# A change to a kernel

A Trainium2 kernel in raw Bass. Each change is traced through the code before it is run; then its result is given, and at the end why.

## The inputs

From the reference program:

~~~python
D_MODEL = 1024
BATCH = 1
SEQ = 512
DEPTH = 2
DEEPNORM_ALPHA = (2 * DEPTH) ** 0.25
DEEPNORM_BETA = (8 * DEPTH) ** -0.25
LN_EPS = 1e-5
ROPE_THETA = 500000.0
ROPE_FRACTION = 4
RWKV_HEAD_DIM = 64
RWKV_DIM = D_MODEL // 2
RWKV_HEADS = RWKV_DIM // RWKV_HEAD_DIM
DECAY_LORA = max(32, int(round(1.8 * D_MODEL ** 0.5 / 32)) * 32)
ICLR_LORA = max(32, int(round(1.8 * D_MODEL ** 0.5 / 32)) * 32)
GATE_LORA = max(32, int(round(0.6 * D_MODEL ** 0.8 / 32)) * 32)
RWKV_GN_EPS = 64e-5
RWKV_PROJ_COLS = 3 * RWKV_DIM + DECAY_LORA + ICLR_LORA + GATE_LORA
MOBA_HEAD_DIM = 128
MOBA_WIDTH = D_MODEL - RWKV_DIM
MOBA_HEADS = MOBA_WIDTH // MOBA_HEAD_DIM
MOBA_BLOCK = 256
MOBA_TOPK = 3
MOBA_Q_CHUNK = 16
AB_IN_COLS = RWKV_PROJ_COLS + 3 * MOBA_WIDTH
AB_OUT_COLS = RWKV_DIM + MOBA_WIDTH
DIL_PAIRS = ((128, 1), (512, 4), (2048, 16))
DIL_GROUPS = len(DIL_PAIRS)
DIL_HEAD_DIM = 128
DIL_HEADS = D_MODEL // DIL_HEAD_DIM
C_WIDTH = DIL_HEADS * DIL_HEAD_DIM
def setup_inputs(seed=0):
    out = dict(first_inputs(seed))
    for name, value in second_inputs(seed + 1).items():
        if name != "x":
            out[name + "_2"] = value
    return out
def setup_inputs(seed=0):
    import zlib
    import numpy as np
    out = dict(_drawn_inputs(seed))
    spreads = {}
    factors = {'ab_w_up': 8.0,
     'ab_a0': 6.435,
     'ab_k_k': 156.455,
     'ab_k_a': 8.0,
     'ab_lnx_g': 8.0,
     'ab_lnx_b': 8.0,
     's5_lambda_re_2': 200.0,
     'mix_gain_2': 3.59,
     'ln_mix_post_2': 3.131,
     'ln_ffn_pre_2': 3.376,
     'ln_ffn_post_2': 48.163,
     's5_lambda_im_2': 24.221,
     's5_b_re_2': 33.704,
     's5_b_im_2': 34.184,
     's5_c_re_2': 34.68,
     's5_c_im_2': 33.864,
     's5_log_dt_2': 24.345}
    for name, (base, spread) in spreads.items():
        noise = np.random.default_rng([zlib.crc32(name.encode()), seed]).standard_normal(out[name].shape)
        drawn = base * np.exp(spread * noise) if base else spread * noise
        out[name] = jnp.asarray(drawn.astype(out[name].dtype))
    for name, factor in factors.items():
        out[name] = (out[name] * factor).astype(out[name].dtype)
    return out
~~~

## The kernel

This version passes the check below. Parts that the changes do not touch are left out, as marked.

~~~python
from collections import namedtuple
from contextlib import ExitStack
import numpy as np
import concourse.bass as bass
from concourse import mybir
F32 = mybir.dt.float32
F32R = mybir.dt.float32r
BF16 = mybir.dt.bfloat16
ALU = mybir.AluOpType
ACT = mybir.ActivationFunctionType
AX = mybir.AxisListType
P = 128
# ... lines 13 to 21 left out
NCH = T // C
# ... lines 23 to 31 left out
CONST_COLS = {"ident": P, "ones": P, "blk": P, "chunk": T, "lmask": 7 * C, "sel": 4 * P, "tile_mean": P, "mean": P,
              "ropec": T, "ropes": T, "rmask": 4 * C, "lmaskt": 6 * C, "eye32": 32, "quarter": 8}
MASK_COLS = {"identb": P, "prev": P, "causal": P, "mod4": P, "prev4": P, "causal4": P, "spare": 640}
def offsets(cols):
    at, out = 0, {}
# ... lines 37 to 40 left out
CONST_AT, CONST_N = offsets(CONST_COLS)
# ... lines 42 to 77 left out
    both = lambda m: np.concatenate([m, m], 0)
# ... lines 79 to 98 left out
class Core:
    def __init__(self, nc, io, ctx):
# ... lines 101 to 113 left out
        at, size = at_of("W"), KT * P * 4
# ... lines 115 to 119 left out
        self.banks = ctx.enter_context(nc.psum_tensor("banks", [P, 8, T], F32))
        self.psum = [self.banks[:, i, :] for i in range(8)]
# ... lines 122 to 135 left out
    def const(self, name, rows=slice(None)):
        a, b = CONST_AT[name]
        return self.consts[rows, a:b]
# ... lines 139 to 161 left out
    def __init__(self, core, name, at=None, end=None):
        core.stage += 1
        self.core, self.nc, self.tag = core, core.nc, f"{name}{core.stage}_"
        self.ctx = ExitStack()
        self.own, self.cleared = [], []
        self.at, self.end = at_of("S") if at is None else at, end_of("W") if end is None else end
# ... lines 168 to 178 left out
        at, self.at = self.at, self.at + (n + 31) // 32 * 32
        assert self.at <= self.end, (self.tag, name, self.at - self.end)
        return self.nc.alloc_sbuf_tensor_at(self.tag + name, shape, dt, offset=at)
    def placed(self, name, shape, at, dt=F32):
# ... lines 183 to 189 left out
        self.cleared, self.core.to_clear = self.core.to_clear, []
# ... lines 191 to 207 left out
def inv_root(act, out, src, sem, bias=0.0, scale=1.0):
    done(act, act.activation(out, src, ACT.Ln, bias=bias, scale=scale), sem)
# ... lines 210 to 220 left out
class Plain(Evac):
    def __init__(self, Z, off=0):
        self.Z, self.off = Z, off
    def act(self, act, core, b, i):
        act.activation(self.Z[:, b + self.off, :], core.bank(i), ACT.Copy).then_inc(core.freed(i), 1)
# ... lines 226 to 247 left out
    def __init__(self, hh, hl, n, before=None):
        self.hh, self.hl, self.before = hh, hl, before
# ... lines 250 to 272 left out
class Gated(Evac):
    pair = 2
    def __init__(self, hh, hl, rms, before=None):
        self.hh, self.hl, self.rms, self.before = hh, hl, rms, before
# ... lines 277 to 281 left out
    def act(self, act, core, b, i):
# ... lines 283 to 289 left out
        act.activation(self.hh[:, m, :], self.prod[:], ACT.Copy).then_inc(self.s.hidden_hi, 1)
# ... lines 291 to 311 left out
class Shift(Evac):
    def __init__(self, Z, at, order, params_in, tiles):
        self.Z, self.at, self.order, self.params_in, self.tiles = Z, at, order, params_in, tiles
# ... lines 315 to 319 left out
    def act(self, act, core, b, i):
# ... lines 321 to 324 left out
        act.activation(self.tmp[b % 2][:, 1:T + 1], core.bank(i), ACT.Copy).then_inc(core.freed(i), 1)
# ... lines 326 to 340 left out
class MobaTiles(Evac):
    def __init__(self, Z, at):
        self.Z, self.at = Z, at
# ... lines 344 to 346 left out
    def act(self, act, core, b, i):
        h, r = divmod(b, 3)
        act.activation(self.Z[:, 15 + 4 * r + h, :], core.bank(i), ACT.Copy, scale=1.0 if r else P ** -0.5).then_inc(core.freed(i), 1)
    def dve(self, dve, core, b, i):
# ... lines 351 to 361 left out
        dve.tensor_tensor(self.cs[:], z, core.const("ropec", rows), ALU.mult).then_inc(self.s.turned, 1)
        dve.wait_ge(self.s.swapped, n + 1)
        dve.tensor_tensor(self.sn[:], self.sw[:], core.const("ropes", rows), ALU.mult).then_inc(self.s.turned, 1)
        dve.wait_ge(self.s.turned, 2 * n + 2)
        dve.tensor_tensor(z, self.cs[:], self.sn[:], ALU.add).then_inc(self.s.roped, 1)
class Moba:
    FROM = 3
    def __init__(self, core, st, Z, O, tiles, cast):
        self.core, self.Z, self.O, self.tiles, self.cast = core, Z, O, tiles, cast
        Y = core.Y
        self.prob, self.probt = Y[:, 0, :], Y[:, 1, :]
        self.vtok = [Y[:, 2 + i, :].rearrange("p (b k) -> p b k", k=P) for i in range(2)]
        self.nm, self.sum, self.inv = (Y[:, 7, 8 * i:8 * i + 1] for i in range(3))
        self.s = st.sems("vturned vtok_out scored negmax expd inverted prob_ready turned turned_out mixed mixed_out", "moba_")
# ... lines 376 to 378 left out
    def values(self, pe, h):
        core, s = self.core, self.s
        core.wait_left(pe, self.b0 + 3 * h + 2)
        if h:
            pe.wait_ge(s.vtok_out, h)
# ... lines 384 to 388 left out
        mm.then_inc(s.vturned, 1)
    def score(self, pe, i, h, qb):
        core, s = self.core, self.s
# ... lines 392 to 399 left out
    def turn(self, pe, i, h, qb):
        core, s = self.core, self.s
# ... lines 402 to 407 left out
    def mix(self, pe, i, h, qb):
        core, s = self.core, self.s
        if qb == 0:
            pe.wait_ge(s.vtok_out, h + 1)
# ... lines 412 to 428 left out
    def act(self, act, j):
        core, s = self.core, self.s
        if self.item(j - 2) and self.item(j - 2)[2] == NT - 1:
            i, h, qb = self.item(j - 2)
            act.wait_ge(s.mixed, i + 1)
            act.activation(self.O[:, 4 + h, :], core.psum[6], ACT.Copy).then_inc(s.mixed_out, 1)
        if self.item(j - 1):
# ... lines 436 to 440 left out
            act.activation(self.probt[:, 0:n], core.psum[4][:, 0:n], ACT.Copy).then_inc(s.turned_out, 1)
        if self.item(j):
            i, h, qb = self.item(j)
            if qb == 0:
                act.wait_ge(s.vturned, h + 1)
                if h >= 2:
                    act.wait_ge(s.mixed, 4 * h - 4)
                act.activation(self.vtok[h % 2], core.psum[5].rearrange("p (b k) -> p b k", k=P), ACT.Copy).then_inc(s.vtok_out, 1)
# ... lines 449 to 454 left out
        core, s = self.core, self.s
# ... lines 456 to 464 left out
class RwkvInputs:
    def __init__(self, core, st, Z, small, norm, gate, AR, elast, shift, moba):
        self.core, self.Z, self.shift, self.moba, self.norm = core, Z, shift, moba, norm[:]
# ... lines 468 to 482 left out
    def middle(self, pe, j):
        core, s = self.core, self.s
        if j == 19:
            pe.wait_ge(core.consts_in, 48)
            pe.wait_ge(self.shift.s.mixed, 1)
            pe.wait_ge(self.moba.s.vtok_out, 4)
            self.rate(pe, 0, 5)
        if j == 23:
            pe.wait_ge(s.decay, 4)
            for c in range(4):
                pe.wait_ge(s.squared, c + 1)
                pe.matmul(core.psum[3 + c], core.const("blk"), self.norm[:, c, :], start=True, stop=True).then_inc(s.kk_sum, 1)
        if j == 25:
            pe.wait_ge(s.clamped, 1)
            for c in range(4):
                pe.wait_ge(s.rk, c + 1)
                pe.matmul(core.psum[3 + c], core.const("blk"), self.rk[c], start=True, stop=True).then_inc(s.rk_sum, 1)
# ... lines 500 to 522 left out
    def act(self, act, j):
        core, s, Z = self.core, self.s, self.Z
# ... lines 525 to 552 left out
        if j == 26:
# ... lines 554 to 558 left out
            for c in range(4):
                act.wait_ge(s.gate_in, c + 1)
                act.activation(self.gate[:, c, :], core.bank(self.moba.b0 + 23 + c), ACT.Copy).then_inc(s.gate_out, 1)
    def dve(self, dve, j):
        core, s, k, a, kk = self.core, self.s, self.k, self.a, self.kk
        if 15 <= j < 19:
            c = j - 15
            dve.wait_ge(self.shift.s.mixed, 4 + c)
            dve.wait_ge(self.moba.s.vturned, c + 1)
# ... lines 568 to 579 left out
        if j == 22:
            dve.wait_ge(self.moba.s.mixed, 16)
            for c in range(4):
                dve.wait_ge(s.decay, c + 1)
                dve.tensor_tensor_scan(self.cum[:, c, :], core.const("chunk"), self.lw[:, c, :], 0.0, ALU.mult, ALU.add).then_inc(s.cum, 1)
        if j == 23:
            dve.wait_ge(s.kk_sum, 4)
            dve.tensor_scalar(self.norm, core.banks[:, 3:7, :], 1e-24, None, ALU.max).then_inc(s.clamped, 1)
# ... lines 588 to 616 left out
class Late:
    def __init__(self, core, st, tag):
        self.core = core
# ... lines 620 to 632 left out
    def pe(self, pe):
        core = self.core
        pe.wait_ge(self.summed, 3)
        pe.matmul(core.psum[MEAN_BANK], core.const("mean"), self.squares[:, 0, :], start=True, stop=True).then_inc(self.total, 1)
    def act(self, act):
        core = self.core
# ... lines 639 to 648 left out
class LayerNorm:
    shifts = True
    def __init__(self, core, st, tag, gain, bias, parts, rms=False, spill=None):
        self.core, self.gain, self.bias, self.spill = core, gain, bias, spill
# ... lines 653 to 672 left out
    def pe_shift(self, pe):
        core = self.core
        core.wait_left(pe, self.b0)
        pe.matmul(core.psum[SHIFT_BANK], core.const("tile_mean"), core.Y[:, 0, :], start=True, stop=True).then_inc(self.s.shift, 1)
# ... lines 677 to 682 left out
        core = self.core
# ... lines 684 to 687 left out
        core = self.core
# ... lines 689 to 711 left out
        core, s, Y = self.core, self.s, self.core.Y
# ... lines 713 to 726 left out
        core, s = self.core, self.s
# ... lines 728 to 735 left out
        core, s, Y, line = self.core, self.s, self.core.Y, self.core.line
# ... lines 737 to 746 left out
        core, s, line = self.core, self.s, self.core.line
# ... lines 748 to 795 left out
        core, s, Y, line = self.core, self.s, self.core.Y, self.core.line
# ... lines 797 to 859 left out
class RmsPost:
    shifts = False
    def __init__(self, core, st, tag, post, parts=None, pre=None, restored=None):
        self.core, self.post, self.pre, self.restored = core, post, pre, restored
# ... lines 864 to 875 left out
        core = self.core
# ... lines 877 to 893 left out
        core, s = self.core, self.s
# ... lines 895 to 901 left out
        core, s, line = self.core, self.s, self.core.line
# ... lines 903 to 907 left out
    def act_last(self, act, evac, whole):
        core, s, line = self.core, self.s, self.core.line
        def square(h):
            i, cols = self.b0 + KD - 1 + h, HALVES[h]
            if isinstance(evac, Plain):
                act.activation(core.Y[:, KD - 1, cols], core.bank(i)[:, cols], ACT.Copy).then_inc(core.freed(i), 1)
# ... lines 914 to 919 left out
        def high(i):
            k, cols = self.items[i]
            act.wait_ge(s.x, i + 1)
            act.activation(self.xh[:, k, cols], core.X[:, k, cols], ACT.Copy, scale=core.param(self.pre, k)).then_inc(self.src_hi, 1)
# ... lines 924 to 942 left out
        core, s, X, Y, line = self.core, self.s, self.core.X, self.core.Y, self.core.line
# ... lines 944 to 1003 left out
class Split:
    items = None
    late = None
    def __init__(self, st, src, parts, landed=None):
        self.src, self.landed = src, landed
# ... lines 1009 to 1011 left out
    def high(self, act, k):
        if self.landed:
            act.wait_ge(self.landed[k], 16)
        act.activation(self.xh[:, k, :], self.src[:, k, :], ACT.Copy).then_inc(self.src_hi, 1)
# ... lines 1016 to 1024 left out
class Begun:
# ... lines 1026 to 1028 left out
        self.src, self.begun, self.rest, self.last = src, begun, rest, last
# ... lines 1030 to 1032 left out
    def high(self, act, k):
        act.activation(self.xh[:, k, :], self.src[:, k, :], ACT.Copy).then_inc(self.src_hi, 1)
# ... lines 1035 to 1041 left out
        self.src_lo, self.before = lo, before
# ... lines 1043 to 1047 left out
    def __init__(self, core, st, tag, n_blocks, kts, segments, source, norm=None, beside=(), ring=GEMM_BANKS, ahead=()):
        self.core, self.source, self.norm, self.beside = core, source, norm, beside
# ... lines 1050 to 1070 left out
class Chain:
    def __init__(self, core, st, parts, aside=None, aside_at=8, split_before=False, split_on=False, begun=None, onward=None, entered=False):
        self.core, self.parts, self.aside, self.aside_at = core, parts, aside, aside_at
# ... lines 1074 to 1081 left out
        core = self.core
# ... lines 1083 to 1094 left out
        core, upto = self.core, min(self.splits + RAW, len(self.core.stream))
        for u in range(core.n_loaded, upto):
            self.load(sp, u)
        core.n_loaded = upto
    def high(self, act, u):
        core = self.core
        n = core.stream[u][1] * P
        more = sum(PIECES - 1 for p in core.in_pieces if p % RAW == u % RAW and p <= u)
        act.wait_ge(core.w_landed[u % RAW], 16 * (u // RAW + 1 + more))
        act.activation(core.w_hi[u % SLOTS][:, 0:n], core.raw[u % RAW][:, 0:n], ACT.Copy).then_inc(core.hi_ready, 1)
    def low(self, dve, u):
        core = self.core
# ... lines 1107 to 1111 left out
        core, first = self.core, self.parts[0].source
# ... lines 1113 to 1151 left out
        core, first = self.core, self.parts[0].source
# ... lines 1153 to 1208 left out
        core = self.core
# ... lines 1210 to 1253 left out
        core, (xh, xl) = self.core, self.onward
        u, bank = core.n_units, GEMM_BANKS[core.ring_at]
# ... lines 1256 to 1265 left out
    def in_halves(self, pe, part, j, before):
        core, src, u, i = self.core, part.source, part.u0 + j, j % part.U
        banks = core.bank(part.b0 + KD - 1), core.bank(part.b0 + KD)
# ... lines 1269 to 1290 left out
    def by_items(self, pe, part):
        core, src = self.core, part.source
        units = range(part.n_outer)
        banks = [core.bank(part.b0 + i) for i in units]
        for n, (k, cols) in enumerate(src.items):
# ... lines 1296 to 1308 left out
            for i in units:
                hi, lo = self.slot(part.u0 + i)
                mm = pe.matmul(banks[i][:, cols], hi[:, w], src.xl[:, k, cols], start=False, stop=last, skip_group_check=True)
# ... lines 1312 to 1314 left out
        core, part = self.core, self.parts[0]
        src, bank, w = part.source, core.bank(part.b0 + i), slice(k * P, (k + 1) * P)
# ... lines 1317 to 1326 left out
    def rest(self, pe, part):
        core, src = self.core, part.source
        units = range(part.n_outer)
        banks = [core.bank(part.b0 + i) for i in units]
        for k in src.rest:
            n, w = src.order.index(k), slice(k * P, (k + 1) * P)
            pe.wait_ge(src.src_hi, n + 1)
            for i in units:
                hi, lo = self.slot(part.u0 + i)
                pe.matmul(banks[i], hi[:, w], src.xh[:, k, :], start=False, stop=False)
                pe.matmul(banks[i], lo[:, w], src.xh[:, k, :], start=False, stop=False)
            pe.wait_ge(src.src_lo, n + 1)
            for i in units:
                hi, lo = self.slot(part.u0 + i)
                mm = pe.matmul(banks[i], hi[:, w], src.xl[:, k, :], start=False, stop=n == KD - 1)
                if n == KD - 1:
                    mm.then_inc(core.unit_used, 1)
    def outer(self, pe, part):
# ... lines 1345 to 1347 left out
        core, src = self.core, part.source
        units = range(part.n_outer)
        banks = [core.bank(part.b0 + i) for i in units]
        if part.u0 and isinstance(src, Split):
            keep_busy(core, pe, SHIFT_BANK, 3)
        for k in range(KD):
            w = slice(k * P, (k + 1) * P)
            for i in units:
# ... lines 1356 to 1361 left out
                pe.matmul(banks[i], hi[:, w], src.xh[:, k, :], start=k == 0, stop=False)
                pe.matmul(banks[i], lo[:, w], src.xh[:, k, :], start=False, stop=False)
# ... lines 1364 to 1367 left out
            for i in units:
                hi, lo = self.slot(part.u0 + i)
                mm = pe.matmul(banks[i], hi[:, w], src.xl[:, k, :], start=False, stop=k == KD - 1)
# ... lines 1371 to 1403 left out
def rwkv(core, st, Z, O, gate, AR, elast, chain, mixed):
    nc, Y = core.nc, core.Y
    half = lambda e: slice(64 * e, 64 * e + 64)
    timed = lambda c: half(c % 2)
    tokens = lambda ap: ap.rearrange("p c n t -> p (c n t)").rearrange("p (a n e t) -> p a n e t", a=2, n=NCH, e=2)
    tok_of = lambda ap, c, e, n: tokens(ap)[timed(c), c // 2, n, e]
# ... lines 1410 to 1412 left out
    groups = [(a, h) for a in range(2) for h in range(2)]
    of_head = lambda ap, c, e, n: ap[timed(c), c // 2, n // 4, e, n % 4]
# ... lines 1415 to 1427 left out
    at, rt = AR[:, :, :, 0, :], AR[:, :, :, 1, :]
# ... lines 1429 to 1437 left out
    PAIR_BANK, TOK_BANK = ((0, 1), (2, 3)), ((4, 5), (6, 7))
    Q_BANK, X_BANK, D_BANKS, XD_BANKS = (6, 7), (2, 3), (4, 5, 4, 5), (0, 1, 4, 5)
    SA_BANKS, H_BANKS, Y_BANKS = slice(0, 2), slice(2, 4), slice(4, 6)
    H_BANK, Y_BANK, VAR_BANK = (2, 3), (4, 5), 6
    TOK = [("b", 0), ("k", 0), ("a", 0), ("b", 1), ("k", 1), ("a", 1), ("v", 0), ("v", 1)]
    TOK_IN = {"b": bt, "k": kt, "a": at, "v": chunked(v)}
# ... lines 1444 to 1450 left out
        both = flat.rearrange("p (c n t) -> p c n t", n=2, t=C)
# ... lines 1452 to 1455 left out
    two_banks = lambda banks: core.banks[:, banks, 0:2 * C].rearrange("p b (q t) -> p q b t", t=C)
    def lvl(name, i):
        m = core.const(name)[:, i * C:(i + 1) * C]
# ... lines 1459 to 1463 left out
    ident = core.const("ident")
# ... lines 1465 to 1467 left out
    level0 = core.const("lmask")[:, 0:C].bitcast(mybir.dt.uint32).rearrange("p (o u t) -> p o u t", o=1, u=1).broadcast_to([P, 2, 4, C])
    MASKED = [3, 6, 8, 10, 13, 16, 18, 20]
    def scalar(act):
        for c in range(2):
            act.activation(bonus[:, c, :], core.psum[3 + c], ACT.Copy).then_inc(s.copied, 1)
        for a_, h in groups:
            act.activation(XT[:, a_, h], lvl("lmask", 6), ACT.Copy).then_inc(s.preset, 1)
        for i, (what, c) in enumerate(TOK):
# ... lines 1476 to 1478 left out
            act.activation(TOK_OUT[what][:, 2 * c:2 * c + 2], core.banks[:, TOK_BANKS[i % 2], :].rearrange("p b (n t) -> p b n t", t=C),
                           ACT.Copy).then_inc(s.tok_out, 1)
# ... lines 1481 to 1483 left out
        for c in range(4):
            act.activation(O[:, c, :], O[:, c, :], ACT.Identity, bias=core.param("gnb", c)).then_inc(s.shifted, 1)
            act.wait_ge(s.d_ready, c + 1)
            act.activation(Aak[:, groups[c][0], groups[c][1]], in_group(D_BANKS[c]), ACT.Copy).then_inc(s.d_out, 1)
        for c in range(4):
            act.wait_ge(s.xd_ready, c + 1)
            act.activation(Aak[:, groups[c][0], groups[c][1]], in_group(XD_BANKS[c]), ACT.Copy).then_inc(s.xd_out, 1)
        for k in source.begun:
            source.high(act, k)
        def answer(n):
            act.wait_ge(s.y_ready, n + 1)
            banks = H_BANKS if n == NCH - 1 else Y_BANKS
            act.activation(paired(at[:, :, n]), two_banks(banks), ACT.Copy).then_inc(s.y_out, 1)
# ... lines 1497 to 1513 left out
        for n in range(NCH):
# ... lines 1515 to 1518 left out
            for c in {2: (0,), 3: (1, 2, 3)}.get(n, ()):
                act.wait_ge(s.gated, c + 1)
                act.activation(gate[:, c, :], gate[:, c, :], ACT.Copy, scale=core.param("gng", c)).then_inc(s.gate_scaled, 1)
# ... lines 1522 to 1524 left out
    def vector(dve):
        dve.tensor_tensor(bonus[:, 2:4], core.banks[:, 5:7, :], v[:, 2:4], ALU.mult).then_inc(s.bonus_ready, 1)
        dve.scalar_tensor_tensor(centred[:], core.const("blk"), -1.0 / 64, ident, ALU.mult, ALU.add).then_inc(s.const_ready, 1)
        def products(p):
            return core.banks[:, PAIR_BANKS[p % 2], :].rearrange("p b (m u) -> p b m u", u=P)
        for a_ in range(2):
            for h in range(2):
                p, g = 4 * a_ + h, 2 * a_ + h
                pairs = products(p)
                dve.wait_ge(s.pairs, p + 1)
                dve.tensor_tensor(Nt[:, a_, h], pairs[:, :, :, 0:C], lvl("rmask", 0), ALU.mult).then_inc(s.masked, 1)
                dve.tensor_tensor(Arb[:, a_, h], pairs[:, :, :, C:P], lvl("rmask", 1), ALU.mult).then_inc(s.masked, 1)
                dve.wait_ge(s.preset, g + 1)
                dve.copy_predicated(XT[:, a_, h], level0, pairs[:, :, :, 0:C]).then_inc(s.masked, 1)
            if not a_:
                dve.wait_ge(s.copied, 2)
                dve.tensor_tensor(bonus[:, 0:2], bonus[:, 0:2], v[:, 0:2], ALU.mult).then_inc(s.bonus_ready, 1)
            dve.wait_ge(s.tok, tok_at("b", a_))
            for h in range(2):
                p = 4 * a_ + 2 + h
                pairs = products(p)
                dve.wait_ge(s.pairs, p + 1)
                dve.tensor_tensor(Aak[:, a_, h], pairs[:, :, :, 0:C], lvl("rmask", 2), ALU.mult).then_inc(s.masked, 1)
                dve.tensor_tensor(Ark[:, a_, h], pairs[:, :, :, C:P], lvl("rmask", 3), ALU.mult).then_inc(s.masked, 1)
            dve.wait_ge(s.tok, tok_at("k", a_))
            dve.wait_ge(s.masked, MASKED[4 * a_ + 1])
            for h in range(2):
                dve.transpose(rows(X[:, a_, h]), rows(XT[:, a_, h])).then_inc(s.x_first, 1)
        for i in range(3):
            chain.low(dve, u0 + i)
        for n in range(1, 22):
# ... lines 1556 to 1561 left out
            if n > 1:
                c = (n - 2) % 4
                view, g = in_group(X_BANK[c % 2]), groups[c]
# ... lines 1565 to 1572 left out
        def question(n):
# ... lines 1574 to 1577 left out
            asked = core.banks[:, pair, 2 * C * i:2 * C * i + 2 * C].rearrange("p b (q t) -> p q b t", t=C)
# ... lines 1579 to 1652 left out
    def tensor(pe):
        def pair(p, of, a_, h):
            banks = PAIR_BANK[p % 2]
# ... lines 1656 to 1659 left out
            for m in range(4):
                for b in range(2):
                    c, n = 2 * a_ + b, 4 * h + m
                    for e in range(2):
                        mm = pe.matmul(core.psum[banks[e]][timed(c), m * P:(m + 1) * P], of[half(e), c, n],
                                       AR[half(e), c, n].rearrange("p a t -> p (a t)"), start=True, stop=True)
            mm.then_inc(s.pairs, 1)
        def tok(i):
            what, a_ = TOK[i]
            banks, src = TOK_BANK[i % 2], TOK_IN[what]
            if i < 2:
                pe.wait_ge(s.copied, 2)
                pe.wait_ge(s.bonus_ready, 1)
            else:
                pe.wait_ge(s.tok_out, i - 1)
            if what == "v":
                pe.wait_ge(s.const_ready, 1)
# ... lines 1677 to 1684 stand in the diff
            pe.wait_ge(s.masked, MASKED[4 * a_ + 2 + h])
            pe.wait_ge(s.tok_out, tok_at("v", a_))
            if g > 1:
                pe.wait_ge(s.d_out, g - 1)
            for b, m, e in in_chunk:
                c, n = 2 * a_ + b, 4 * h + m
                mm = pe.matmul(core.psum[D_BANKS[g]][timed(c), of_bank(e, m)], of_head(Aak, c, e, n), tok_of(tokV, c, e, n), start=True, stop=True)
# ... lines 1692 to 1710 left out
        def level_products(n, g):
            last = n > 16
            a_, h = groups[g]
# ... lines 1714 to 1718 left out
            for b, m, e in in_chunk:
                rows_ = timed(b)
                q, xt = Q[rows_, g % 2, e, m], XT[rows_, a_, h, e, m]
# ... lines 1722 to 1724 left out
        for l in range(1, 6):
            for g in range(4):
                n += 1
                a_, h = groups[g]
# ... lines 1729 to 1735 left out
                for b, m, e in in_chunk:
                    rows_ = timed(b)
                    mm = pe.matmul(core.psum[Q_BANK[g % 2]][rows_, of_bank(e, m)], Nt[rows_, a_, h, e, m], X[rows_, a_, h, e, m], start=True, stop=True)
# ... lines 1739 to 1747 left out
        for g, (a_, h) in enumerate(groups):
            pe.wait_ge(s.x_sum, 17 + g)
            pe.wait_ge(s.d_out, 4)
            for b, m, e in in_chunk:
                rows_ = timed(b)
                mm = pe.matmul(core.psum[XD_BANKS[g]][rows_, of_bank(e, m)], XT[rows_, a_, h, e, m], Aak[rows_, a_, h, e, m], start=True, stop=True)
            mm.then_inc(s.xd_ready, 1)
        def asked(ns, banks):
            for i, n in enumerate(ns):
                for c, q, b, e in heads:
                    mm = pe.matmul(core.psum[banks[b]][half(e), (2 * i + q) * C:(2 * i + q + 1) * C], tok_of(tokA, c, e, n), of_head(XT, c, e, n),
                                   start=True, stop=True)
            mm.then_inc(s.a_ready, 1)
        def told(n):
            pe.wait_ge(s.a_out, n)
            pe.wait_ge(s.h_out, n)
            for c, q, b, e in heads:
                mm = pe.matmul(core.psum[e][timed(c), q * C:(q + 1) * C], at[half(e), c, n], states[half(e), n % 2, c], start=True, stop=True)
            mm.then_inc(s.sa_ready, 1)
        answers = lambda n, c, e: SAs[timed(c), n % 2, c - c % 2 + e] if n else of_head(Aak, c, e, 0)
# ... lines 1768 to 1794 left out
        def var(i):
# ... lines 1796 to 1800 left out
            pe.matmul(core.psum[VAR_BANK][:, 0:4 * C * n], core.const("blk"), rhs, start=True, stop=True).then_inc(s.var, 1)
# ... lines 1802 to 1857 left out
class GateRows:
    AT = 5
    def __init__(self, core, st, x):
        self.core, self.x = core, x
# ... lines 1862 to 1870 left out
        core, s, x, l = self.core, self.s, self.x, self.l
# ... lines 1872 to 1880 left out
    def dve(self, dve, j):
        core, s, x, l, cum, parts, mid = self.core, self.s, self.x, self.l, self.cum, self.parts, self.mid
# ... lines 1883 to 1885 left out
        if j == self.AT:
# ... lines 1887 to 1889 left out
            one = core.const("ones")[:, 0:1].broadcast_to([P, T])
# ... lines 1891 to 1906 left out
            dve.wait_ge(s.row, 7)
            dve.tensor_scalar(cum[h], x[ml], -1.0, None, ALU.mult).then_inc(s.low, 1)
            dve.wait_ge(s.row, 8)
            dve.tensor_copy(parts[h], l[f]).then_inc(s.split, 1)
# ... lines 1911 to 1917 stand in the diff
        self.vtok = [st.placed(f"fox_vtok{i}", [P, NT, P], LINE_AT(n)) for i, n in enumerate((SS2, SUM))]
        small = at + 2 * TILE
        self.nm, self.sum, self.inv = (st.placed("fox_" + n, [P, 1], small + 32 * i) for i, n in enumerate(("nm", "sum", "inv")))
        self.items = [(h, qb) for h in range(4) for qb in range(NT)]
        self.s = st.sems("vturned vtok_out scored negmax expd inverted prob_ready turned turned_out mixed mixed_out", "fox_")
    def item(self, j):
        return j - self.FROM
# ... lines 1925 to 1934 stand in the diff
        h, qb = self.items[i]
        rows, n = HALF_ROWS[h % 2], (qb + 1) * P
        out = core.psum[3][:, 0:n]
        selb = core.const("sel").bitcast(BF16).rearrange("p (h k two) -> p h k two", k=P, two=2)[:, :, :, 1]
        if i == 0:
# ... lines 1940 to 1944 left out
        pe.matmul(out, selb[0:96, h, :], self.gates.parts[0:96, 0:n], start=False, stop=False)
        pe.matmul(core.psum[3][:, n - P:n], core.mask("identb"), core.mask("causal"), start=False, stop=True).then_inc(s.scored, 1)
    def turn(self, pe, i):
        core, s = self.core, self.s
        h, qb = self.items[i]
# ... lines 1950 to 1956 stand in the diff
        mm.then_inc(s.turned, 1)
    def mix(self, pe, i):
        core, s = self.core, self.s
        h, qb = self.items[i]
        rows = HALF_ROWS[h % 2]
        pe.wait_ge(s.turned_out, i + 1)
        for b in range(qb + 1):
            mm = pe.matmul(core.psum[7][rows, 0:P], self.vtok[h // 2][:, b, rows], self.probt[:, b * P:(b + 1) * P], start=b == 0, stop=b == qb)
# ... lines 1965 to 1969 left out
    def answer(self, pe, j):
        i = self.item(j)
        if i == 0:
            self.transpose_values(pe, 0)
        if 1 <= i <= 16:
            self.turn(pe, i - 1)
        if i == 16:
# ... lines 1977 to 1992 stand in the diff
            if i > 1:
                act.wait_ge(s.mixed, i - 1)
            act.activation(self.probt[:, 0:(qb + 1) * P], core.psum[7][:, 0:(qb + 1) * P], ACT.Copy).then_inc(s.turned_out, 1)
        if 0 <= i < 16:
            h, qb = self.items[i]
# ... lines 1998 to 2004 left out
        if 1 <= i <= 16:
# ... lines 2006 to 2008 left out
            act.activation(self.v[rows, h // 2, qb * P:(qb + 1) * P], core.psum[7][rows, 0:P], ACT.Copy).then_inc(s.mixed_out, 1)
# ... lines 2010 to 2012 left out
        core, s = self.core, self.s
# ... lines 2014 to 2029 left out
        at = at_of("H") + 2 * PIECE[1] * TILE
# ... lines 2031 to 2033 left out
class Prepare:
    LOGS, SUMS, CONV = 19, 20, 21
    def __init__(self, core, st, Z, scan, to):
        self.core, self.Z, self.scan, self.to = core, Z, scan, to
        self.s = st.sems("log logsig b conv delta", "late_")
    def act(self, act, j):
        core, s, tmp, f = self.core, self.s, self.to.first, self.Z[:, 2:4, :]
# ... lines 2041 to 2048 left out
    def dve(self, dve, j):
        core, s, tmp, b, f = self.core, self.s, self.to.first, self.to.b, self.Z[:, 2:4, :]
        if j == self.SUMS:
# ... lines 2052 to 2054 left out
            for c in range(2):
                dve.tensor_tensor_scan(b[:, c, :], core.const("chunk"), tmp[:, c, :], 0.0, ALU.mult, ALU.add).then_inc(s.b, 1)
# ... lines 2057 to 2071 left out
                gp.wait_ge(self.scan.s.x_used, 6)
            d, bb = Hgrn.blocks(to[:], m), Hgrn.blocks(b[:], m)
            gp.tensor_tensor(d, bb, bb[:, :, m - 1:m].broadcast_to([P, T // m, 2 * m]), ALU.subtract).then_inc(s.delta, 1)
        gp.wait_ge(s.delta, 2)
class BesideProjection:
# ... lines 2077 to 2082 stand in the diff
        self.forget.answer(pe, j)
    def middle(self, pe, j):
        self.forget.middle(pe, j)
    def act(self, act, j):
        self.scan.act(act, j)
        self.gates.act(act, j)
        self.forget.act(act, j)
        self.prepare.act(act, j)
    def dve(self, dve, j):
        self.gates.dve(dve, j)
        self.forget.maxima(dve, j)
        self.scan.dve(dve, j)
        self.forget.normalise(dve, j)
        self.prepare.dve(dve, j)
class Mlstm:
    PAIRED = (0, 2, 1, 3)
    def __init__(self, core, st, Z, source, low, conv, at):
        self.core, self.Z, self.conv = core, Z, conv
# ... lines 2101 to 2123 left out
    def turn(self, pe):
        core, s, ml = self.core, self.s, slice(32, 36)
        ident = core.const("ident")
        for c in range(2):
            for b in range(NT):
                mm = pe.transpose(core.psum[3 + c][:, b * P:(b + 1) * P], core.Y[:, 6 + c, b * P:(b + 1) * P], ident)
            mm.then_inc(s.vt, 1)
        for b in range(NT):
            mm = pe.matmul(core.psum[5][:, 4 * b:4 * b + 4], self.source[:, b * P:(b + 1) * P], ident[ml, 32:36], start=True, stop=True)
        mm.then_inc(s.vt, 1)
    def score(self, pe, i):
        core, s = self.core, self.s
# ... lines 2136 to 2148 left out
        core, s = self.core, self.s
# ... lines 2150 to 2158 left out
    def values(self, act):
        core, s = self.core, self.s
        for h in range(4):
            c, rows = h // 2, HALF_ROWS[h % 2]
            act.wait_ge(s.vt, c + 1)
            act.activation(self.vaug[:, h, :, rows], core.psum[3 + c].rearrange("p (b k) -> p b k", k=P)[:, :, rows], ACT.Copy).then_inc(s.tok_out, 1)
        act.wait_ge(s.vt, 3)
        act.activation(self.gtok[:], core.psum[5][:, 0:4 * NT].rearrange("p (b k) -> p b k", k=4), ACT.Copy).then_inc(s.tok_out, 1)
# ... lines 2167 to 2184 left out
        core, s = self.core, self.s
# ... lines 2186 to 2216 left out
        core, s = self.core, self.s
# ... lines 2218 to 2230 left out
        core, s = self.core, self.s
# ... lines 2232 to 2234 left out
class Hgrn:
    LEVELS = (1, 2, 4, 8, 16, 32)
    def __init__(self, core, st, Z, made):
        self.core, self.b = core, made.b
        at = lambda n, i, shape: st.placed("hg_" + n, [P, 2, *shape], at_of("S") + i * TILE)
        self.kk, self.ke = at("k", 0, [T]), at("ke", 4, [T])
        self.W = [at(f"W{i}", 8 + 4 * i, [T]) for i in range(2)]
        self.qe, self.S = at("qe", 2, [T]), at("S", 6, [NCH, C])
# ... lines 2243 to 2254 left out
    def values_out(self, act, c):
        act.wait_ge(self.s.tok, c + 1)
        act.activation(self.tokV[:, c], self.core.psum[c].rearrange("p (n t) -> p n t", t=C), ACT.Copy).then_inc(self.s.tok_out, 1)
    def keys_out(self, act, c):
        act.wait_ge(self.s.tok, 3 + c)
        act.activation(self.tokK[:, c], self.core.psum[2].rearrange("p (n t) -> p n t", t=C), ACT.Copy).then_inc(self.s.tok_out, 1)
# ... lines 2261 to 2273 left out
    def out(self, act, c):
        act.wait_ge(self.s.o_ready, 1)
        act.activation(self.core.Y[:, 2 + c, :], self.core.psum[c], ACT.Copy).then_inc(self.s.o_out, 1)
# ... lines 2277 to 2311 left out
    def gather(self, dve, i):
        core, s = self.core, self.s
        m = 6 if i == 0 else i - 1
        mask = core.const("lmask")[:, m * C:(m + 1) * C].rearrange("p (o t) -> p o t", o=1)
        bank = core.banks[:, 0:2, :].rearrange("p c (n t) -> p (c n) t", t=C)
# ... lines 2317 to 2332 left out
    def tok(self, pe, bank, src, c):
        ident = self.core.const("ident")
        for n in range(NCH):
            for half in HALF_ROWS:
                mm = pe.matmul(self.core.psum[bank][half, n * C:(n + 1) * C], src[half, c, n * C:(n + 1) * C], ident[half, half], start=True, stop=True)
# ... lines 2338 to 2390 left out
class HeadTiles(Evac):
# ... lines 2392 to 2397 left out
    def timed(r, ap):
        return ap.rearrange("p (b i c) -> p b c i", b=NT, c=4) if r == 0 else ap.rearrange("p (j c) -> p c j", c=4) if r < 3 else ap
# ... lines 2400 to 2403 left out
    def act(self, act, core, b, i):
# ... lines 2405 to 2411 left out
        if h and r == 4:
            act.wait_ge(s.vturned, 2 * h)
        z = self.heads.tile(h, r)
        act.activation(self.laid(r, z), self.timed(r, core.bank(i)), ACT.Copy, scale=P ** -0.5 if r < 3 else 1.0).then_inc(core.freed(i), 1)
    def dve(self, dve, core, b, i):
# ... lines 2417 to 2421 left out
        laid, timed = (lambda ap: self.laid(r, ap)), (lambda ap: self.timed(r, ap))
# ... lines 2423 to 2426 left out
        dve.tensor_tensor(laid(self.cs), laid(z), timed(core.const("ropec", rows)), ALU.mult).then_inc(self.s.turned, 1)
        dve.wait_ge(self.s.swapped, n + 1)
        dve.tensor_tensor(laid(self.sn), laid(self.sw), timed(core.const("ropes", rows)), ALU.mult).then_inc(self.s.turned, 1)
        dve.wait_ge(self.s.turned, 2 * n + 2)
        dve.tensor_tensor(z, self.cs, self.sn, ALU.add).then_inc(self.s.roped, 1)
class Dilated:
    FROM = 4
# ... lines 2434 to 2437 left out
    def __init__(self, core, st, ring, parts):
# ... lines 2439 to 2448 left out
        self.s = st.sems("rekeyed vturned vtok_out scored negmax expd logged lse spread exchanged shifted other total inverted summed scaled "
# ... lines 2450 to 2491 left out
    def values(self, pe, h, half):
# ... lines 2493 to 2495 left out
        if 2 * h + half:
            pe.wait_ge(s.vtok_out, 2 * h + half)
# ... lines 2498 to 2501 left out
        mm.then_inc(s.vturned, 1)
# ... lines 2503 to 2510 left out
    def turn(self, pe, h, n):
# ... lines 2512 to 2519 left out
    def mix(self, pe, h, n):
        core, s = self.core, self.s
        out, turned = core.psum[6], lambda b: self.probt[:, b * P:(b + 1) * P]
        if n == 0:
            pe.wait_ge(s.vtok_out, 2 * h + 2)
# ... lines 2525 to 2556 left out
    def act(self, act, j):
# ... lines 2558 to 2562 left out
        for h, _ in self.heads_at(j, (1,)):
# ... lines 2564 to 2566 left out
            act.activation(self.rekeyed.rearrange("p (c j) -> p c j", c=4), self.tile(h, 3).rearrange("p (j c) -> p c j", c=4),
                           ACT.Copy).then_inc(s.rekeyed, 1)
        for h, half in self.heads_at(j, (4, 5)):
            act.wait_ge(s.vturned, 2 * h + half + 1)
# ... lines 2571 to 2573 left out
            act.activation(to, core.psum[5].rearrange("p (b k) -> p b k", k=P), ACT.Copy).then_inc(s.vtok_out, 1)
        for h, n in self.heads_at(j, (6, 7, 8)):
# ... lines 2576 to 2579 left out
            act.activation(self.probt[:, cols], core.psum[4][:, cols], ACT.Copy).then_inc(s.turned_out, 1)
# ... lines 2581 to 2596 left out
        for h, _ in self.heads_at(j, (9,)):
            act.wait_ge(s.mixed, 3 * h + 3)
            act.activation(self.in_time(self.xh[:, h, :]), self.result(), ACT.Copy).then_inc(s.src_hi, 1)
# ... lines 2600 to 2719 left out
class HeadNorms:
# ... lines 2721 to 2748 left out
    def total(self, pe, k):
# ... lines 2750 to 2755 left out
        pe.matmul(self.core.psum[2], self.core.const("blk"), self.sq[i % 2][:], start=True, stop=True).then_inc(s.total, 1)
# ... lines 2757 to 2777 left out
def late_mixers(core, st, Z, gates, made, chain, restore):
# ... lines 2779 to 2964 left out
    def tensor(pe):
        hgrn.turn_values(pe, 0)
        hgrn.turn_values(pe, 1)
        mlstm.turn(pe)
# ... lines 2969 to 3140 left out
class S5Scan:
    INPUT_AT = (6, 8, 10, 12, 14, 16, 18, 20)
    OUTPUT_AT = (15, 15, 15, 15, 19, 19, 23, 23)
# ... lines 3144 to 3156 left out
    def pe(self, pe, j):
# ... lines 3158 to 3168 left out
                first = (32 * g + 64 * i) % P
                rows = slice(first, first + 32)
                mm = pe.matmul(core.psum[4 + i], self.BT[rows, i, g // 4, :], u[rows, g // 4, :], start=True, stop=True)
            mm.then_inc(s.bu_ready, 1)
        groups = [g for g, at in enumerate(self.OUTPUT_AT) if j == at]
# ... lines 3174 to 3179 stand in the diff
                pe.matmul(core.psum[6][rows(g), :], self.Cc[:, 0, g, :], self.cs[:, g, :], start=True, stop=False)
            for g in groups:
                pe.matmul(core.psum[6][rows(g), :], self.Cc[:, 1, g, :], self.sn[:, g, :], start=False, stop=True).then_inc(s.x_used, 1)
    def middle(self, pe, j):
# ... lines 3184 to 3313 left out
def second_layers(core, Z, gates, made):
    with Stage(core, "second") as st:
# ... lines 3316 to 3330 left out
        forget = Forget(core, st, Z[:, 6:8, :], Z[:, 8:10, :], Y[:, 4:6, :], rows, at_of("consts") + 4 * CONST_AT["ropec"][0])
        prepare = Prepare(core, st, Z, scan, made)
        beside = BesideProjection(rows, forget, scan, prepare, core.n_blocks)
# ... lines 3334 to 3476 left out
def kernel(**inputs):
# ... lines 3478 to 3484 left out
    io["rows"] = nc.dram_tensor("rows", (8, T), F32, kind="Internal").ap()
# ... lines 3486 to 3489 left out
~~~

## The check

Each version is built for the chip and then run in the instruction-level simulator with its race detector on. The run must end, and the outputs must be finite and agree with the reference within bounds. A version can fail by a data race, a semaphore race, a deadlock, NaN or inf, wrong values, a read of memory that it has not written, or a refusal by the build. The simulator fills memory that was never written with NaN and refuses most reads of bytes that still belong to an earlier tile. The race detector takes semaphore waits and drains, with what follows from them, as order. Queue order serves between TensorE's matmuls and transposes, except in the row-tile case below; on another engine it does not order a compute instruction's write after an earlier compute instruction's read, whatever the distance. It also counts as data races, when nothing orders them, two engines on one PSUM bank and 32-partition quadrant, reads included; two matmuls from different row tiles of one tiling mode into one bank and quadrant; and two Pool instructions in which different Q7 cores both read or both write the same 16 partitions, the cores being counted from each operand's start partition. A wait on an engine's compute instruction covers its earlier compute instructions. Most reads of SBUF or PSUM bytes last written under another tensor's name are refused, padding included.

## Change 1, to the kernel above

~~~diff
--- before.py
+++ after.py
@@ -1677,8 +1677,13 @@
             turn = centred[:] if what == "v" else ident
             for n in range(NCH):
                 for b in range(2):
-                    c = 2 * a_ + b
-                    mm = pe.matmul(core.psum[banks[n // 4]][timed(c), n % 4 * P:(n % 4 + 1) * P], src[:, c, n], turn, start=True, stop=True)
+                    c, out = 2 * a_ + b, core.psum[banks[n // 4]][timed(b)]
+                    if n % 2:
+                        mm = pe.matmul(out[:, n % 4 * P:(n % 4 + 1) * P], src[:, c, n], turn, start=True, stop=True)
+                        continue
+                    for e in range(2):
+                        mm = pe.matmul(out[:, n % 4 * P + 64 * e:n % 4 * P + 64 * e + 64], src[half(e), c, n], turn[half(e), half(e)],
+                                       start=True, stop=True)
             mm.then_inc(s.tok, 1)
         def values_in(g):
             a_, h = groups[g]
@@ -1911,7 +1916,7 @@
             dve.wait_ge(s.low, 1)
             dve.scalar_tensor_tensor(x[ml], l[ml], -1.0, x[ml], ALU.mult, ALU.subtract).then_inc(s.low, 1)
 class Forget:
-    FROM = 8
+    FROM, SECOND = 8, 4
     def __init__(self, core, st, q, k, v, gates, at):
         self.core, self.q, self.k, self.v, self.gates = core, q, k, v, gates
         self.prob, self.probt = (st.placed("fox_" + n, [P, T], at + i * TILE) for i, n in enumerate(("prob", "probt")))
@@ -1925,10 +1930,8 @@
     def transpose_values(self, pe, c):
         s = self.s
         self.core.wait_left(pe, self.b0 + 7 + c)
-        if c:
-            pe.wait_ge(s.vtok_out, c)
         for b in range(NT):
-            mm = pe.transpose(self.core.psum[7][:, b * P:(b + 1) * P], self.v[:, c, b * P:(b + 1) * P], self.core.const("ident"))
+            mm = pe.transpose(self.core.psum[7 - c][:, b * P:(b + 1) * P], self.v[:, c, b * P:(b + 1) * P], self.core.const("ident"))
         mm.then_inc(s.vturned, 1)
     def score(self, pe, i):
         core, s = self.core, self.s
@@ -1950,7 +1953,7 @@
         if i:
             pe.wait_ge(s.mixed_out, i)
         else:
-            pe.wait_ge(s.vtok_out, 2)
+            pe.wait_ge(s.vtok_out, 1)
         pe.wait_ge(s.prob_ready, i + 1)
         for b in range(qb + 1):
             mm = pe.transpose(core.psum[7][:, b * P:(b + 1) * P], self.prob[:, b * P:(b + 1) * P], core.const("ident"))
@@ -1977,16 +1980,19 @@
             self.mix(pe, 15)
     def middle(self, pe, j):
         i = self.item(j)
-        if i == 1:
+        if i == self.SECOND:
             self.transpose_values(pe, 1)
         if 2 <= i <= 16:
+            if i == 10:
+                pe.wait_ge(self.s.vtok_out, 2)
             self.mix(pe, i - 2)
     def act(self, act, j):
         core, s = self.core, self.s
         i = self.item(j)
-        if 0 <= i < 2:
-            act.wait_ge(s.vturned, i + 1)
-            act.activation(self.vtok[i][:], core.psum[7].rearrange("p (b k) -> p b k", k=P), ACT.Copy).then_inc(s.vtok_out, 1)
+        if i in (0, self.SECOND):
+            c = int(i > 0)
+            act.wait_ge(s.vturned, c + 1)
+            act.activation(self.vtok[c][:], core.psum[7 - c].rearrange("p (b k) -> p b k", k=P), ACT.Copy).then_inc(s.vtok_out, 1)
         if 1 <= i <= 16:
             h, qb = self.items[i - 1]
             act.wait_ge(s.turned, i)
@@ -2077,6 +2083,7 @@
     def __init__(self, gates, forget, scan, prepare, b0):
         self.gates, self.forget, self.scan, self.prepare = gates, forget, scan, prepare
         gates.b0 = forget.b0 = scan.b0 = prepare.b0 = b0
+        scan.bank_left = forget.s.vtok_out
     def pe(self, pe, j):
         self.forget.ask(pe, j)
         self.scan.pe(pe, j)
@@ -3174,6 +3181,8 @@
         if groups:
             rows = lambda g: slice(32 * (g % 4), 32 * (g % 4) + 32)
             pe.wait_ge(s.x_ready, 2 * groups[-1] + 2)
+            if groups[0] == 0:
+                pe.wait_ge(self.bank_left, 2)
             if groups[0] == 4:
                 pe.wait_ge(s.out, 1)
             for g in groups:
~~~

### Trace

1. The hunks, in diff order:
   - Hunk 1, `tok` in `rwkv`: for even `n`, one matmul over 128 contraction rows becomes two over 64 rows (`half(e)`). It touches `TOK_BANK` banks 4 to 7, `src`, `turn` and `s.tok`. `timed(c)` becomes `timed(b)`.
   - Hunk 2, `Forget`: adds `SECOND = 4`.
   - Hunk 3, `transpose_values`: the wait on `vtok_out` for `c` = 1 goes, and the bank becomes `7 - c`.
   - Hunk 4, `turn`: the first item waits for `vtok_out` 1 instead of 2.
   - Hunk 5, `middle` and `act`: the second transposition moves from item 1 to item 4. A wait for `vtok_out` 2 is added at i = 10. The act copy reads `psum[7 - c]`.
   - Hunk 6, `BesideProjection`: sets `scan.bank_left = forget.s.vtok_out`.
   - Hunk 7, `S5Scan.pe`: waits for `bank_left` 2 before the first groups write bank 6.

2. Hunk 1, indices. With c = 2·a_ + b, c % 2 = b, so `timed(b)` equals `timed(c)`. The old output is `[timed(c), n % 4 * P:(n % 4 + 1) * P]`, 64 partitions by 128 columns, and `banks[n // 4]` with two banks gives NCH = 8 and C = 64. The new pieces cover columns 0:64 and 64:128 of the same window. All columns are written.

3. Hunk 1, values. Is dropping the off-diagonal blocks of `turn` correct? For e = 0, rows 0:64 of `src` meet `turn[0:64, 0:64]`; for e = 1, rows 64:128 meet `turn[64:128, 64:128]`. `ident` is zero outside these blocks. `centred` is built from `blk` times -1/64 plus `ident`. `blk` stands for sums within a 64-row head, as the name and the factor 1/64 suggest; its construction is left out. With that reading, the products agree with the old ones. Each matmul has `start=True, stop=True` and its columns do not accumulate, so the bit-clearing by the second `start` loses nothing in data already written.

4. Hunk 1, row tiles. Which array tiles do the two pieces occupy? At a_ = 0, i = 0: `TOK[0]` is ("b", 0) and `TOK_BANK[0]` is (4, 5).
   - n = 0, b = 0, e = 0: operands start at partition 0 with 64 rows, output `psum[4][0:64, 0:64]`. Row tile 0, column tile 0.
   - n = 0, b = 0, e = 1: operands start at partition 64 with 64 rows, output `psum[4][0:64, 64:128]`. Row tile 64, column tile 0.
   
   Both are 64-row by 64-column tiles, so one tiling mode. Both write bank 4, quadrants 0 and 1. The column ranges are disjoint, but the Trainium skill's page on PSUM says that the protected unit is bank × quadrant, not address, and that two TensorE writes from different row tiles of one mode into one bank and quadrant raise the collision error or give silently wrong sums.

5. Does anything order e = 0 before e = 1? Between the two `pe.matmul` calls there is no wait and no increment; `mm.then_inc(s.tok, 1)` sits after the whole `n` loop. The check excepts row tiles from queue order. The Trainium skill's TensorE page has matmuls in separate row groups starting about 4 ns apart, running concurrently. In-order completion there does not separate the writes in time. So the suspicion stands: an unordered pair.

6. Do later trips differ? n = 2, b = 1: e = 0 and e = 1 both write `psum[4][64:128, 256:384]` from row tiles 0 and 64: the same conflict in quadrants 2 and 3. n = 6, b = 1: bank 5, again the same. n = 7 uses 128 rows with one row tile, which adds nothing. With i = 7 the banks are (6, 7) and the pattern repeats. The neighbouring code shows the contrast: `pair` sends row half `e` to `psum[banks[e]]`, a separate bank per row tile; `told` uses `psum[e]`; the level products write `[rows_]` from `[rows_]`, so row tile and quadrant move together.

7. Hunks 2 to 5, bank 7. With FROM = 8, item 0 is j = 8. `answer` transposes c = 0 into bank 7, act waits `vturned` 1, copies, and raises `vtok_out` to 1. `turn(0)` then waits for 1 before writing bank 7, which is now enough because the c = 1 transposes use bank 6. Closed by `pe.wait_ge(s.vtok_out, 1)`.

8. Item 4, j = 12. PE middle waits `wait_left(b0 + 8)`, transposes `v[:, 1]` into bank 6 and raises `vturned` to 2; act at i = 4 waits 2 and copies to `vtok[1]`. Could this deadlock? PE then runs `mix(2)`, which needs `turned_out` 3, raised by act at i = 3. Act at i = 4 needs only the transposes that stand before that mix. No cycle.

9. First read of `vtok[1]`: `mix(i - 2)` with h // 2 = 1 begins at item 8, i = 10, exactly where the wait for 2 stands. `v[:, 1]` is overwritten by act only for items with h >= 2, after item 8's mix, so after the transposes read it. Closed by the `mixed` chain.

10. Bank 6 shared with `S5Scan`: the first output groups come at j = 15 (`OUTPUT_AT[0]` = 15), with `groups[0] == 0`. PE waits `bank_left` 2, which act raised at j = 12. Act's read of bank 6 is thus ordered before those matmuls. Whether a projection bank or other beside-work uses bank 6 before j = 12 rests on left-out lines (`GEMM_BANKS`, `ring`); no finding is made from it. `bank_left` is set in the constructor, before any emission.

11. Weighing. The Forget hunks close on printed waits. The row-tile conflict of step 4 occurs on every call of `tok` with even `n`, in adjacent PE instructions without a wait, and `rwkv` runs ahead of the second layers. Values would agree in arithmetic, so the first failure to be expected is the race detector's report on bank 4: a PSUM conflict between row tiles 0 and 64.

Verdict before the run: it fails with a data race (chance of passing: 4 in 100).

### Result

The version failed with a data race.

~~~text
PsumBankConflict: PSUM bank conflict (core 0): PE WRITE(banks) and the earlier PE WRITE(banks) both use PSUM bank 4, partitions 0-31, and nothing orders them: the earlier instruction is PE instruction #833 and engine PE is only synchronized with PE instructions through #800. PSUM collision: two Tensor Engine matmuls from different row tiles (stationary operands at SBUF partitions 0 and 64, tiling mode 64x64) write the same PSUM bank quadrant (partitions 0-63 and 0-63) without ordering. The PE array runs different row tiles of one tiling mode concurrently; on trn2 this is NRT error 1004 (PSUM_COLLISION) at 4 or more fp32 columns per matmul and silently wrong sums at 1-2 columns.
Prior Instruction I-3183 :  PE Matmult wait:S[first2_rwkv_bonus_ready]>=1 out=[dt.float32@banks_set+2048:[[4096, 64], [1, 64]]] in=[dt.float32@consts_49_set:[[3816, 64], [1, 64]], dt.float32@Z1_82_set+9728:[[13824, 64], [1, 64]]] start_tensor_calc=True stop_tensor_calc=True tile_size=(64, 64) tile_position=(0, 0) 
Current Instruction I-3184 :  PE Matmult out=[dt.float32@banks_set+2112:[[4096, 64], [1, 64]]] in=[dt.float32@consts_49_set+244288:[[3816, 64], [1, 64]], dt.float32@Z1_82_set+894464:[[13824, 64], [1, 64]]] start_tensor_calc=True stop_tensor_calc=True tile_size=(64, 64) tile_position=(64, 0) 
~~~

## Trying a fix

Step 4 found this fault and step 5 the missing order. The message's instructions I-3183 and I-3184 are e = 0 and e = 1 at n = 0, b = 0: row tiles 0 and 64 in bank 4, at byte offsets 2048 and 2112 elements. A repair must give each row tile its own bank, as `pair` does.

~~~diff
--- before.py
+++ after.py
@@ -1477,6 +1477,6 @@
             if what == "v":
                 act.wait_ge(s.bonus_ready, 2)
-            act.activation(TOK_OUT[what][:, 2 * c:2 * c + 2], core.banks[:, TOK_BANKS[i % 2], :].rearrange("p b (n t) -> p b n t", t=C),
-                           ACT.Copy).then_inc(s.tok_out, 1)
+            laid = TOK_OUT[what][:, 2 * c:2 * c + 2].rearrange("p c n t -> p (c n t)").rearrange("p (n e t) -> p e n t", e=2, t=C)
+            act.activation(laid, core.banks[:, TOK_BANKS[i % 2], :].rearrange("p b (n t) -> p b n t", t=C), ACT.Copy).then_inc(s.tok_out, 1)
             if 2 <= i < 5:
                 chain.high(act, u0 + i - 2)
@@ -1678,10 +1678,7 @@
             for n in range(NCH):
                 for b in range(2):
-                    c, out = 2 * a_ + b, core.psum[banks[n // 4]][timed(b)]
-                    if n % 2:
-                        mm = pe.matmul(out[:, n % 4 * P:(n % 4 + 1) * P], src[:, c, n], turn, start=True, stop=True)
-                        continue
+                    c = 2 * a_ + b
                     for e in range(2):
-                        mm = pe.matmul(out[:, n % 4 * P + 64 * e:n % 4 * P + 64 * e + 64], src[half(e), c, n], turn[half(e), half(e)],
+                        mm = pe.matmul(core.psum[banks[e]][timed(b), n * C:(n + 1) * C], src[half(e), c, n], turn[half(e), half(e)],
                                        start=True, stop=True)
             mm.then_inc(s.tok, 1)
~~~

Row tile e now writes only `banks[e]`, eight windows of C = 64 columns fill its 512, and the copy restores the n, e, t order that `tokens` reads. Odd n must split too, since one matmul cannot span two banks. Later row-tiled writes to these banks likely follow `tok_out`. The risks are a left-out direct reader of the old bank layout, a copy destination that will not merge its dimensions, and a hidden clash on bank 6 in the `Forget` hunks. Passing is more likely than not. Chance of passing: 77 in 100.

The patched version passed the check.

The passing run confirms the cure: `banks[e]` holds only row tile e within `tok`. The cause's "byte offsets 2048 and 2112 elements" is wrong: both are element offsets. The line that a repair must give each row tile its own bank is too strict: separate quadrants, or a wait between the two row tiles' writes, would also meet the rule. The patch gives up the single 128-row matmul that the change kept for odd `n`. The forecast guessed at left-out lines about later writes and readers. The patched version was not run on a chip.

## Why change 1 failed

The deciding rule is in the check's text, the message and the Trainium skill's PSUM page: two row tiles of one mode must not write one bank and quadrant without order, disjoint columns or not. Before the change each product ran over all 128 contraction rows, so queue order was enough. A chip would be harmed too: the skill page reports error 1004 at four or more fp32 columns per matmul, and each piece has 64.

The trace in hindsight. Steps 4 and 5 decided it, and both hold. One sentence of step 8 is too narrow: by the printed lines act at item 4 also waits for `turned` 4 and `mixed` 3, not only for the transposes. The patched version keeps those lines and ran to its end, so the finding of no cycle stands.

Step 3's view of `blk` rested on left-out construction lines; the patched version still drops the off-diagonal blocks, now for every `n`, and its outputs agreed with the reference. Step 10's question about other users of bank 6 also rested on left-out code. The patched version keeps the `Forget` and `bank_left` hunks, so its pass bears out steps 7 to 10 and settles the doubt of step 10 for this check, though not for the chip.

To carry over. When a contraction is split into row halves, check that matmuls from different row tiles of one tiling mode do not write the same PSUM bank and quadrant without a wait or drain that orders them; disjoint columns do not separate them.
